# Query projection for the PEER key scores moved one trip ahead, over two alternating query buffers

A Trainium2 kernel in Tile, reviewed for correctness before it was run.

## The reference

~~~python
import math
import jax, jax.numpy as jnp
from jax import lax
import numpy as np
D_MODEL = 1024
BATCH = 1
SEQ = 512
DEPTH = 1
DEC_BATCH = 8
DEC_SEQ = 4
PAST_LEN = 4096
PAGE_SIZE = 128
MIX_WIDTH = D_MODEL
RET_WIDTH = MIX_WIDTH // 2
CONV_WIDTH = MIX_WIDTH - RET_WIDTH
RET_HEADS = 4
RET_DK = RET_WIDTH // RET_HEADS
RET_DV = RET_WIDTH // RET_HEADS
RET_CHUNK = 128
ROPE_BASE = 10000.0
CONV_K = 31
IN_WIDTH = 4 * RET_WIDTH + 2 * CONV_WIDTH
PEER_HEADS = 8
N_KEYS = 128
N_EXPERTS = N_KEYS * N_KEYS
PEER_DQ = 256
PEER_TOPK = 16
PEER_BLOCK = 128
ALPHA = (2.0 * DEPTH) ** 0.25
BETA = (8.0 * DEPTH) ** -0.25
LN_EPS = 1e-5
kernel_name = "hymba_retnet_conformer_peer_step"
def layer_norm(x, g, b):
    xf = x.astype(jnp.float32)
    mu = jnp.mean(xf, axis=-1, keepdims=True)
    var = jnp.mean(jnp.square(xf - mu), axis=-1, keepdims=True)
    y = (xf - mu) * lax.rsqrt(var + LN_EPS)
    return (y * g.astype(jnp.float32) + b.astype(jnp.float32)).astype(x.dtype)
def head_norm(x):
    xf = x.astype(jnp.float32)
    mu = jnp.mean(xf, axis=-1, keepdims=True)
    var = jnp.mean(jnp.square(xf - mu), axis=-1, keepdims=True)
    return ((xf - mu) * lax.rsqrt(var + LN_EPS)).astype(x.dtype)
def rope_tables(pos, dtype):
    inv_freq = ROPE_BASE ** (-jnp.arange(0, RET_DK, 2, dtype=jnp.float32) / RET_DK)
    ang = pos.astype(jnp.float32)[:, None] * inv_freq[None, :]
    return jnp.cos(ang)[:, None, :].astype(dtype), jnp.sin(ang)[:, None, :].astype(dtype)
def apply_rope(t, cos, sin):
    t1, t2 = t[..., : RET_DK // 2], t[..., RET_DK // 2:]
    return jnp.concatenate([t1 * cos - t2 * sin, t1 * sin + t2 * cos], axis=-1)
def retention(q, k, v, r0, log_gamma):
    b, t, h, _ = q.shape
    c = min(t, RET_CHUNK)
    n = t // c
    dt = q.dtype
    qc = q.reshape(b, n, c, h, RET_DK)
    kc = k.reshape(b, n, c, h, RET_DK)
    vc = v.reshape(b, n, c, h, RET_DV)
    i = jnp.arange(c, dtype=jnp.float32)
    rel = i[:, None] - i[None, :]
    lg = log_gamma[:, None, None]
    dmask = jnp.where(rel >= 0, jnp.exp(jnp.maximum(rel, 0.0) * lg), 0.0).astype(dt)
    decay_in = jnp.exp((i[None, :] + 1.0) * log_gamma[:, None]).astype(dt)
    decay_out = jnp.exp((c - 1.0 - i[None, :]) * log_gamma[:, None]).astype(dt)
    chunk_decay = jnp.exp(c * log_gamma)[:, None, None].astype(dt)
    scores = jnp.einsum('bnihd,bnjhd->bnhij', qc, kc) * dmask
    o_intra = jnp.einsum('bnhij,bnjhe->bnihe', scores, vc)
    kv = jnp.einsum('bnjhd,bnjhe,hj->bnhde', kc, vc, decay_out)
    def step(r, kv_n):
        return chunk_decay * r + kv_n, r
    r_final, r_prev = lax.scan(step, r0, jnp.moveaxis(kv, 1, 0))
    r_prev = jnp.moveaxis(r_prev, 0, 1)
    o_cross = jnp.einsum('bnihd,bnhde,hi->bnihe', qc, r_prev, decay_in)
    return (o_intra + o_cross).reshape(b, t, h, RET_DV), r_final
def conformer_conv(ca, cg, buf, dw_kernel, dw_bias, ln_g, ln_b):
    u = ca * jax.nn.sigmoid(cg)
    xpad = jnp.concatenate([buf, u], axis=1)
    y = lax.conv_general_dilated(
        xpad, dw_kernel[:, None, :], window_strides=(1,), padding='VALID',
        dimension_numbers=('NWC', 'WIO', 'NWC'), feature_group_count=CONV_WIDTH) + dw_bias
    y = jax.nn.silu(layer_norm(y, ln_g, ln_b))
    return y, xpad[:, -(CONV_K - 1):]
def peer(x2d, w_query, sub_keys_1, sub_keys_2, peer_u, peer_v):
    t = x2d.shape[0]
    nb = -(-t // PEER_BLOCK)
    xp = jnp.pad(x2d, ((0, nb * PEER_BLOCK - t), (0, 0))).reshape(nb, PEER_BLOCK, D_MODEL)
    def block(xb):
        q = (xb @ w_query).reshape(PEER_BLOCK, PEER_HEADS, PEER_DQ)
        q1, q2 = q[..., : PEER_DQ // 2], q[..., PEER_DQ // 2:]
        s1 = jnp.einsum('phd,hkd->phk', q1, sub_keys_1)
        s2 = jnp.einsum('phd,hkd->phk', q2, sub_keys_2)
        v1, i1 = lax.top_k(s1, PEER_TOPK)
        v2, i2 = lax.top_k(s2, PEER_TOPK)
        cand = (v1[..., :, None] + v2[..., None, :]).reshape(PEER_BLOCK, PEER_HEADS, PEER_TOPK * PEER_TOPK)
        sv, ci = lax.top_k(cand, PEER_TOPK)
        e1 = jnp.take_along_axis(i1, ci // PEER_TOPK, axis=-1)
        e2 = jnp.take_along_axis(i2, ci % PEER_TOPK, axis=-1)
        idx = e1 * N_KEYS + e2
        gate = jax.nn.softmax(sv.astype(jnp.float32), axis=-1).astype(xb.dtype)
        u = jnp.take(peer_u, idx, axis=0)
        act = jax.nn.gelu(jnp.einsum('phkd,pd->phk', u, xb), approximate=False)
        vv = jnp.take(peer_v, idx, axis=0)
        return jnp.einsum('phk,phkd->pd', gate * act, vv)
    out = lax.map(block, xp)
    return out.reshape(nb * PEER_BLOCK, D_MODEL)[:t]
def decoder_layer(x, r0, buf, cos, sin, log_gamma, w_in, b_in, dw_kernel, dw_bias,
                  conv_ln_g, conv_ln_b, w_out, ln1_g, ln1_b, w_query, sub_keys_1,
                  sub_keys_2, peer_u, peer_v, ln2_g, ln2_b):
    b, t, _ = x.shape
    proj = jnp.einsum('btd,de->bte', x, w_in) + b_in
    q, k, v, g, ca, cg = jnp.split(proj, 6, axis=-1)
    q = apply_rope(q.reshape(b, t, RET_HEADS, RET_DK), cos, sin)
    k = apply_rope(k.reshape(b, t, RET_HEADS, RET_DK), cos, sin) * (RET_DK ** -0.5)
    v = v.reshape(b, t, RET_HEADS, RET_DV)
    o, r_new = retention(q, k, v, r0, log_gamma)
    ret_out = jax.nn.silu(g) * head_norm(o).reshape(b, t, RET_WIDTH)
    conv_out, buf_new = conformer_conv(ca, cg, buf, dw_kernel, dw_bias, conv_ln_g, conv_ln_b)
    mix = jnp.einsum('bte,ed->btd', jnp.concatenate([ret_out, conv_out], axis=-1), w_out)
    x = layer_norm(ALPHA * x + mix, ln1_g, ln1_b)
    ffn = peer(x.reshape(b * t, D_MODEL), w_query, sub_keys_1, sub_keys_2, peer_u, peer_v)
    x = layer_norm(ALPHA * x + ffn.reshape(b, t, D_MODEL), ln2_g, ln2_b)
    return x, r_new, buf_new
def setup_inputs(seed: int = 0) -> dict:
    key = jax.random.key(seed)
    ks = jax.random.split(key, 24)
    def nrm(k, shape, scale):
        return jax.random.normal(k, shape, jnp.float32) * scale
    s_in = D_MODEL ** -0.5
    w_in = jnp.concatenate([
        nrm(ks[0], (DEPTH, D_MODEL, RET_WIDTH), s_in),
        nrm(ks[1], (DEPTH, D_MODEL, RET_WIDTH), s_in),
        nrm(ks[2], (DEPTH, D_MODEL, RET_WIDTH), s_in * BETA),
        nrm(ks[3], (DEPTH, D_MODEL, RET_WIDTH), s_in),
        nrm(ks[4], (DEPTH, D_MODEL, CONV_WIDTH), s_in),
        nrm(ks[5], (DEPTH, D_MODEL, CONV_WIDTH), s_in),
    ], axis=-1)
    return {
        "x_prompt": nrm(ks[6], (BATCH, SEQ, D_MODEL), 1.0),
        "x_sample": nrm(ks[7], (DEC_BATCH, DEC_SEQ, D_MODEL), 1.0),
        "state_retention": nrm(ks[8], (DEPTH, DEC_BATCH, RET_HEADS, RET_DK, RET_DV), 0.3),
        "cache_conv": nrm(ks[9], (DEPTH, DEC_BATCH, CONV_K - 1, CONV_WIDTH), 0.5),
        "w_in": w_in,
        "b_in": nrm(ks[10], (DEPTH, IN_WIDTH), 0.02),
        "dw_kernel": nrm(ks[11], (DEPTH, CONV_K, CONV_WIDTH), CONV_K ** -0.5),
        "dw_bias": nrm(ks[12], (DEPTH, CONV_WIDTH), 0.02),
        "conv_ln_g": 1.0 + nrm(ks[13], (DEPTH, CONV_WIDTH), 0.02),
        "conv_ln_b": nrm(ks[14], (DEPTH, CONV_WIDTH), 0.02),
        "w_out": nrm(ks[15], (DEPTH, MIX_WIDTH, D_MODEL), MIX_WIDTH ** -0.5 * BETA),
        "ln1_g": 1.0 + nrm(ks[16], (DEPTH, D_MODEL), 0.02),
        "ln1_b": nrm(ks[17], (DEPTH, D_MODEL), 0.02),
        "w_query": nrm(ks[18], (DEPTH, D_MODEL, PEER_HEADS * PEER_DQ), s_in),
        "sub_keys_1": nrm(ks[19], (DEPTH, PEER_HEADS, N_KEYS, PEER_DQ // 2), (PEER_DQ // 2) ** -0.5),
        "sub_keys_2": nrm(ks[20], (DEPTH, PEER_HEADS, N_KEYS, PEER_DQ // 2), (PEER_DQ // 2) ** -0.5),
        "peer_u": nrm(ks[21], (DEPTH, N_EXPERTS, D_MODEL), s_in),
        "peer_v": nrm(ks[22], (DEPTH, N_EXPERTS, D_MODEL), BETA * PEER_HEADS ** -0.5),
        "ln2_g": 1.0 + nrm(ks[23], (DEPTH, D_MODEL), 0.02),
        "ln2_b": nrm(jax.random.fold_in(key, 99), (DEPTH, D_MODEL), 0.02),
    }
def reference(x_prompt, x_sample, state_retention, cache_conv, w_in, b_in, dw_kernel,
              dw_bias, conv_ln_g, conv_ln_b, w_out, ln1_g, ln1_b, w_query, sub_keys_1,
              sub_keys_2, peer_u, peer_v, ln2_g, ln2_b):
    dt = x_prompt.dtype
    log_gamma = jnp.log(1.0 - 2.0 ** (-5.0 - jnp.arange(RET_HEADS, dtype=jnp.float32)))
    cos_p, sin_p = rope_tables(jnp.arange(x_prompt.shape[1]), dt)
    cos_s, sin_s = rope_tables(PAST_LEN + jnp.arange(x_sample.shape[1]), dt)
    bp = x_prompt.shape[0]
    yp, ys = x_prompt, x_sample
    ret_p, conv_p, ret_s, conv_s = [], [], [], []
    for l in range(DEPTH):
        params = (w_in[l], b_in[l], dw_kernel[l], dw_bias[l], conv_ln_g[l], conv_ln_b[l],
                  w_out[l], ln1_g[l], ln1_b[l], w_query[l], sub_keys_1[l], sub_keys_2[l],
                  peer_u[l], peer_v[l], ln2_g[l], ln2_b[l])
        r0 = jnp.zeros((bp, RET_HEADS, RET_DK, RET_DV), dt)
        buf0 = jnp.zeros((bp, CONV_K - 1, CONV_WIDTH), dt)
        yp, rp, cp = decoder_layer(yp, r0, buf0, cos_p, sin_p, log_gamma, *params)
        ys, rs, cs = decoder_layer(ys, state_retention[l], cache_conv[l], cos_s, sin_s, log_gamma, *params)
        ret_p.append(rp)
        conv_p.append(cp)
        ret_s.append(rs)
        conv_s.append(cs)
    return (yp, ys, jnp.stack(ret_p), jnp.stack(conv_p), jnp.stack(ret_s), jnp.stack(conv_s))
_drawn_inputs = setup_inputs
def setup_inputs(seed=0):
    import zlib
    import numpy as np
    out = dict(_drawn_inputs(seed))
    spreads = {}
    factors = {'dw_bias': 4.716,
     'conv_ln_g': 18.189,
     'conv_ln_b': 35.664,
     'ln2_g': 23.428,
     'ln2_b': 23.394}
    for name, (base, spread) in spreads.items():
        noise = np.random.default_rng([zlib.crc32(name.encode()), seed]).standard_normal(out[name].shape)
        drawn = base * np.exp(spread * noise) if base else spread * noise
        out[name] = __import__('jax').numpy.asarray(drawn.astype(out[name].dtype))
    for name, factor in factors.items():
        out[name] = (out[name] * factor).astype(out[name].dtype)
    return out
~~~

## The kernel before

This version passed the check below.

Parts that the change does not touch are left out, as marked.

~~~python
from contextlib import ExitStack
import numpy as np
import concourse.bass as bass
import concourse.tile as tile
from concourse import mybir
from concourse._compat import with_exitstack
F32 = mybir.dt.float32
F32R = mybir.dt.float32r
BF = mybir.dt.bfloat16
HF = mybir.dt.float16
I32 = mybir.dt.int32
U32 = mybir.dt.uint32
I16 = mybir.dt.int16
AF = mybir.ActivationFunctionType
OP = mybir.AluOpType
AX = mybir.AxisListType
PSUM = bass.MemoryType.PSUM
D = 1024
NP, NS = 512, 32
NT = NP + NS
SB, SQ = 8, 4
H, DH, C = 4, 128, 128
CW, CK = 512, 31
PH, NK, TK = 8, 128, 16
PAST = 4096
ALPHA = 2.0 ** 0.25
EPS = 1e-5
NR = NT - 128
NG2 = NS + 128
ND = NR - NG2
TB = 8
GS = 2.0 ** 13
KX = 48
K5 = 40
K4 = (56, 120)
UV = 4
FREE = 8
TB_AT = {30: (0, 1), 36: (1, 1), 42: (2, 2), 50: (4, 2), 88: (6, 2)}
SECOND = 34
SLOTS_BEHIND = ((7, 1), (8, 3), (10, 5), (11, 7), (13, 9))
TURNS = (24, 2.2)
TURN = (90, 92)
S_AT = 8
GATED = 116
EG = (32, 20, 44, 32)
E0S = (0, 32, 52, 96)
ROWS = [(a, TK // (a + 1)) for a in range(TK)]
NCAND = sum(n for _, n in ROWS)
def _consts():
    f = np.float32
    parts = {}
    pos = np.concatenate([np.arange(128), PAST + np.tile(np.arange(SQ), SB), np.arange(128, NP)]).astype(f)
# ... lines 53 to 75 left out
    parts["blk"] = np.tile((sb[:, None] == np.arange(SB)[None, :]) * 1.0, (H, 1))
    parts["ident"] = np.eye(128)
    parts["onesm"] = np.full((128, 128), 1.0 / CW)
    parts["eye32"] = np.tile(np.eye(32), (4, 1))
# ... lines 80 to 90 left out
GAMMA = [1.0 - 2.0 ** (-5.0 - h) for h in range(H)]
@with_exitstack
def tile_step(ctx: ExitStack, tc: tile.TileContext, a, o):
    nc = tc.nc
    V, S, T, G = nc.vector, nc.scalar, nc.tensor, nc.gpsimd
    per = ctx.enter_context(tc.tile_pool(name="per", bufs=1))
    gp = ctx.enter_context(tc.tile_pool(name="gp", bufs=3))
    gw = ctx.enter_context(tc.tile_pool(name="gw", bufs=3))
    wps, right = ExitStack(), ExitStack()
    wp = wps.enter_context(tc.tile_pool(name="wp", bufs=4, side="right", reuse_waits="tile"))
    first = ExitStack()
    sel = [first.enter_context(tc.tile_pool(name="sel", bufs=2, side="right"))]
    scratch = [sel[0]]
    dr = ctx.enter_context(tc.tile_pool(name="dr", bufs=1, space=bass.MemoryType.DRAM))
    front = ExitStack()
    gx = front.enter_context(tc.tile_pool(name="gx", bufs=1, reuse_waits="tile"))
    fe = front.enter_context(tc.tile_pool(name="fe", bufs=1, reuse_waits="tile"))
    wk = front.enter_context(tc.tile_pool(name="wk", bufs=2, reuse_waits="tile"))
    ps = front.enter_context(tc.tile_pool(name="ps", bufs=5, space=PSUM, reuse_waits="tile"))
    ps0 = front.enter_context(tc.tile_pool(name="ps0", bufs=3, space=PSUM, reuse_waits="tile"))
# ... lines 111 to 113 left out
    def mmps():
        turn[0] += 1
        return banks[turn[0] % len(banks)].tile([128, 512], F32, name="mm")
    xt_v = a["xT"]
    lead2 = gp.tile([128, 2048], F32, name="g")
    xT0 = lead2[:, 0:8 * 160].rearrange("p (k t) -> p k t", k=8)
    cst = [fe.tile([128, CONST.shape[1]], F32, name="cst"), per.tile([128, CONST2.shape[1]], F32, name="cst2")]
# ... lines 121 to 123 left out
    cols = per.tile([128, 24 + 12 + 4 * CK], F32, name="cols")
# ... lines 125 to 127 left out
    def load_w(view, c0, places=(), after=None):
        ws = []
        for q in range(2):
            w = wp.tile([128, 8, 256], F32, name="w") if not places or places[q] is None else places[q]
# ... lines 132 to 136 left out
    def load_win(blk):
        return load_w(a["w_in"], blk * 512)
    blk = fe.tile([128, 8 * (NR - NS) + 8 * NR], F32, name="blk")
    kept = [blk[:, j * 2048:(j + 1) * 2048].rearrange("p (k e) -> p k e", k=8) for j in range(3)]
# ... lines 141 to 148 left out
    def bc_row(name, src, n, pool=per, q=nc.scalar, after=None):
        t = pool.tile([128, n], F32, name=name)
# ... lines 151 to 155 left out
    def shared():
        return per.tile([128, 2 * D], F32, name="ln")
# ... lines 158 to 166 left out
    def behind(ins, other):
        tc.add_manual_dep(ins.ins, other.ins.name, mybir.DependencyInfo(
            mybir.DependencyClass.NoSync, mybir.DependencyReason.DATA), reason="order")
    def await_(ins, other):
        tc.add_manual_dep(ins.ins, other.ins.name, mybir.DependencyInfo(
            mybir.DependencyClass.Sync, mybir.DependencyReason.DATA), reason="order")
    def small(name, shape, dt=F32, bufs=2):
        return wk.tile(shape, dt, name=name, bufs=bufs)
    iot = per.tile([128, NK, 2], HF, name="iot")
# ... lines 176 to 182 left out
    row = per.tile([128, NK], BF, name="row")
    G.iota(row, pattern=[[1, NK]], base=0, channel_multiplier=0, allow_small_or_imprecise_dtypes=True)
    unit_k = per.tile([128, 2], F32, name="unit_k")
    G.memset(unit_k[:, 0:1], 1.0)
    G.memset(unit_k[:, 1:2], float(NK))
    mhalf = per.tile([128, 1], F32, name="mhalf")
    G.memset(mhalf, -0.5)
    eps_c = per.tile([128, 1], F32, name="eps_c")
# ... lines 191 to 194 left out
    def pick(name, shape, dt=F32, bufs=2):
        return sel[0].tile(shape, dt, name=name, bufs=bufs if len(sel) < 2 else 1)
    u_p = fe.tile([128, 4, CK + NP], F32, name="u_p")
    G.memset(u_p[:, :, 0:CK - 1], 0.0)
    G.memset(u_p[:, :, CK - 1 + NP:], 0.0)
    dwt = fe.tile([128, 4, 4, 8], F32, name="dwt")
# ... lines 201 to 205 left out
    u_s = fe.tile([128, 4, SB, CK - 1 + SQ], F32, name="u_s")
    Rst = fe.tile([128, H, DH], F32, name="Rst")
    def project(w, m, xT, c0, n):
        p = mmps()
        if "begun" not in steps:
# ... lines 211 to 216 left out
    def rope_steps(w, blk, xT, n, col0, outs):
        for h in range(H):
            p = project(w, h, xT, 0, n)
            b = b_col[:, blk * 4 + h:blk * 4 + h + 1]
            B = small("ropeB", [128, 416], bufs=1)[:, :n]
# ... lines 222 to 232 left out
    def glu(wcg, wca, xT, n, p0, s0=None, ms=range(4)):
        first = None
        for m in ms:
            p = project(wcg, m, xT, 0, n)
            sg = small("sg", [128, 416], bufs=1)
            ins = S.activation(sg[:, :n], p, AF.Sigmoid, bias=b_col[:, 20 + m:21 + m])
            first = first or ins
            p = project(wca, m, xT, 0, n)
            bca = b_col[:, 16 + m:17 + m]
            L = n if s0 is None else s0
# ... lines 243 to 249 left out
    def silu_gate(w, xT, n, outs, table):
        for m in range(4):
            p = project(w, m, xT, 0, n)
            b = b_col[:, 12 + m:13 + m]
            if table:
# ... lines 255 to 267 left out
    def store_u(m, L, p0):
        u_dram[m] = dr.tile([128, L + CK], F32, name=f"u_dram{m}")
# ... lines 270 to 326 left out
    def project_v(w, xT, c0, v=None):
# ... lines 328 to 331 left out
        if v is None:
            v = fe.tile([128, 512], F32, name="v", bufs=4)
        V.tensor_add(v, p, bv[0])
        return v
    def project_vs(w, xT, c0, after):
# ... lines 337 to 343 left out
        v = fe.tile([128, 512], F32, name="v", bufs=4)
# ... lines 345 to 370 left out
    def k_tokens(kT, c0):
# ... lines 372 to 375 left out
        for h in range(H):
            S.activation(kt[:, h * DH:(h + 1) * DH], pt[:, h * DH:(h + 1) * DH], AF.Copy, scale=cc("kc_p")[:, h:h + 1])
        return kt
    def scores(qT, kT, c0):
# ... lines 380 to 393 left out
    def advance(chunk, kt, v):
# ... lines 395 to 398 left out
        if chunk == 0:
            S.activation(Rst.rearrange("p h d -> p (h d)"), pk, AF.Copy)
        else:
            for h in range(H):
# ... lines 403 to 408 left out
    def retain_s(qT, kT, v, gT):
# ... lines 410 to 416 left out
        kt = small("ktok", [128, 512], bufs=1)[:, 0:DH]
        S.activation(kt, pa[:, 128:256], AF.Copy, scale=cc("kc_s"))
        yield
        sc = small("sc", [128, 512])[:, 0:128]
# ... lines 421 to 426 left out
        for b, place in ((0, states), (6, states6), (2, room[:, 0:D]), (4, room[:, D:])):
# ... lines 428 to 431 left out
            for j in range(2):
                S.activation(vx[:, j * DH:(j + 1) * DH], v, AF.Copy, scale=cc("blk")[:, b + j:b + j + 1])
                cs = slice((b + j) * SQ, (b + j + 1) * SQ)
                S.activation(qm[:, j, :, cs], qT[:, :, cs], AF.Copy)
            if b in (2, 4):
                load_states(b, r0, nc.sync)
# ... lines 438 to 441 left out
            yield
            for h0 in (0, 2):
                pks = [mmps()[:, 0:256] for _ in range(2)]
                for h, pk in zip((h0, h0 + 1), pks):
                    T.matmul(pk, kt[rows[h]], vx[rows[h]], start=True, stop=True)
                for h, pk in zip((h0, h0 + 1), pks):
                    updates.append(V.scalar_tensor_tensor(
                        r0[:, :, h], r0[:, :, h], float(GAMMA[h] ** SQ),
# ... lines 450 to 456 left out
    def caches():
# ... lines 458 to 460 left out
        t = small("on", [128, 512])
        S.activation(t[:CK - 1], p[:CK - 1], AF.Copy)
        nc.sync.dma_start(o[3][0, 0], t[:CK - 1])
        un = small("oT", [128, 128], bufs=1)
# ... lines 465 to 468 left out
        t = small("on", [128, 512])
        S.activation(t[:NS], p[:NS], AF.Copy)
        for b in range(SB):
            nc.sync.dma_start(o[5][0, b, CK - 1 - SQ:], t[b * SQ:(b + 1) * SQ])
        behind(nc.sync.dma_start(o[5][0, :, 0:CK - 1 - SQ], a["cache_conv"][0, :, SQ:]), lastk)
    def layer_norm(t, n, g, b, src=None, table=False):
        st = gw.tile([128, 2, 6], F32, name="lst", bufs=3)
        mv = gw.tile([128, 2], F32, name="lmv", bufs=3)
# ... lines 477 to 480 left out
        rs = gw.tile([128, 1], F32, name="lrs", bufs=3)
# ... lines 482 to 512 left out
    def mix_s(x1, gT, y, wo):
# ... lines 514 to 519 left out
        for j in range(4):
            c = slice(j * 256, (j + 1) * 256)
            V.scalar_tensor_tensor(x1[:NS, c], x1[:NS, c], ALPHA, p[j * NS:(j + 1) * NS, 0:256], op0=OP.mult, op1=OP.add)
    def mix_norm(x1, n, x1T, c0, src=None, after=None):
        layer_norm(x1, n, ln[0], ln[1], src)
        for q in range(2):
# ... lines 526 to 529 left out
            for k in range(4):
                mm = T.transpose(pt[:, k, :n], x1[:n, (q * 4 + k) * 128:(q * 4 + k + 1) * 128], ident[:n, :n])
                if after is not None:
                    behind(mm, after)
            S.activation(x1T[:, q * 4:q * 4 + 4, c0:c0 + n], pt[:, :, :n], AF.Copy)
    def keys_or_scratch():
        return scratch[0].tile([128, 2 * D], F32, name="keys", bufs=1)
    keys = []
    def load_keys(q=nc.scalar, after=None, pool=None):
        room = pool.tile([128, 2 * D], F32, name="keys") if pool else keys_or_scratch()
        keys[:] = [room.rearrange("p (h s k) -> p h s k", h=PH, s=2)]
        load = q.dma_start(keys[0], a["keysT"])
        if after is not None:
# ... lines 543 to 550 left out
    def key_scores(heads, sb, p0=0):
        p = mmps()
        w = heads[0][1](0).shape[1]
        for b, (h, q_of) in enumerate(heads):
            for s in range(2):
                T.matmul(p[p0 + b * w:p0 + (b + 1) * w, s * NK:(s + 1) * NK], q_of(s), keys[0][:, h, s], start=True,
                         stop=True)
        S.activation(sb.rearrange("p s k -> p (s k)"), p[p0:p0 + len(heads) * w, :2 * NK], AF.Copy)
    def retrieve(score_of, hs, n, E, gate, e0, later=None):
        nh = len(hs)
# ... lines 561 to 585 left out
        else:
            S.activation(ci[:n], cand[:n, 1], AF.Copy)
        pf = pick("pf", [128, nh, TK, 2], BF)
        V.tensor_copy(pf[:n], pu[:n].unsqueeze(3).to_broadcast([n, nh, TK, 2]))
# ... lines 590 to 618 left out
    def gather(x1, idx, gate, acc, slots):
        late = len(slots) == 128 and x1 is not x1_0
        for k in slots:
# ... lines 622 to 630 left out
            t = shared() if pool is per else pool.tile([128, 2 * D], F32, name="g")
# ... lines 632 to 636 left out
            if at >= 0:
                tc.add_manual_dep(fetch.ins, marks[at].ins.name, mybir.DependencyInfo(
                    mybir.DependencyClass.Sync, mybir.DependencyReason.DATA), reason="pace")
            act = gw.tile([128, 2], F32, name="act")
# ... lines 641 to 651 left out
            wgt = gw.tile([128, 1], F32, name="wgt")
# ... lines 653 to 655 left out
            if turn > 0:
                behind(gate_, turns[0][min(turn, len(turns[0]) - 1)])
            S.activation(wgt, act[:, 1:2], AF.Copy, scale=gate[:, k:k + 1])
            v = t[:, D:]
            if k == slots[0]:
                S.activation(acc, v, AF.Copy, scale=wgt)
            else:
                V.scalar_tensor_tensor(acc, v, wgt, acc, op0=OP.mult, op1=OP.add)
# ... lines 664 to 679 left out
    x1_0 = per.tile([128, D], F32, name="x1_0")
    x1_dram = dr.tile([NG2, D], F32, name="x1_dram")
    E0 = per.tile([128, PH, TK], F32, name="E0")
    GT0 = per.tile([128, PH, TK], F32, name="GT0")
    I0 = per.tile([128, PH * TK], I32, name="I0")
    acc0 = per.tile([128, D], F32, name="acc")
    GSP = {"s": (32, 4), "b": (128, 1)}
    Eg, GTg, Ig = {}, {}, {}
    for g, (w_, r_) in GSP.items():
        Eg[g] = per.tile([128, PH // r_, TK], F32, name=f"E{g}")
        GTg[g] = per.tile([128, PH // r_, TK], F32, name=f"GT{g}")
        Ig[g] = per.tile([128, PH // r_ * TK], I32, name=f"I{g}")
    e1T = per.tile([128, ND], F32, name="e1T")
    e1H = per.tile([128, ND], HF, name="e1H")
    e2T = per.tile([128, ND], HF, name="e2T")
    gtT = per.tile([128, 2, ND], HF, name="gtT")
    n = NR
    lead = gp.tile([128, 4, 4, 128], F32, name="g")
# ... lines 698 to 701 left out
    samples = fe.tile([128, 4, 4, NS], F32, name="samples")
# ... lines 703 to 707 left out
    W0[2] = load_w(a["w_in"], 2 * 512, [t.rearrange("p (k e) -> p k e", k=8) for t in (
        gx.tile([128, 2 * D], F32, name="g"), per.tile([128, 8 * n], F32, name="x1T")[:, 0:2 * D])])
# ... lines 710 to 727 left out
    load_keys(nc.gpsimd, lastq)
    wo = load_w(a["w_out"], 0) + load_w(a["w_out"], 512, [kept[2], None], lastq)
    x1T0 = gp.tile([128, 8, 128], F32, name="g")
    xr = fe.tile([128, D], F32, name="xr0")
# ... lines 732 to 737 left out
    scaled = per.tile([128, 128], F32, name="scaled")
    S.activation(scaled, ident, AF.Copy, scale=ALPHA)
    mix_norm(x1_0, 128, x1T0, 0, [x1_0[:, 0:512], x1_0[:, 512:]])
    g0_gates = GT0.rearrange("p h k -> p (h k)")
    advance(0, k_tokens(k0, 0), v0)
    states = fe.tile([128, D], F32, name="states")
    states6 = fe.tile([128, D], F32, name="xr0")
    for b, place in ((0, states), (6, states6)):
        behind(load_states(b, place.rearrange("p (b h e) -> p b h e", b=2, h=H)), lastk)
    xT = per.tile([128, 8, n], F32, name="x1T")
    nc.scalar.dma_start(xT[:, :, NS:], xt_v[:, :, 160:])
    x1T, xT = xT, xT[:, :, NS:]
    banks[:] = [ps0]
    led = []
    for h0 in range(0, PH, 2):
        w = load_w(a["w_query"], h0 * 256)
        qq = small("qe", [128, 4, 128], bufs=1)
        for hs in ([h0], [h0 + 1]) if h0 == 0 else ([h0, h0 + 1],):
            for h in hs:
                for s in range(2):
                    m = (h - h0) * 2 + s
                    S.activation(qq[:, m], project(w, m, x1T0, 0, 128), AF.Copy)
            retrieve(fresh(lambda h, s: qq[:, (h - h0) * 2 + s]), hs, 128, E0, GT0, hs[0],
                     led and (lambda ins: behind(ins, led[0])))
            ss = slice(hs[0] * TK, (hs[-1] + 1) * TK)
# ... lines 763 to 766 left out
    tc.cur_priority = now + 1100
    gather0 = gather(x1_0, I0, g0_gates, acc0, range(PH * TK))
    for _ in range(K5):
        next(gather0)
    tc.cur_priority = now
    first.close()
    qp = ExitStack()
    qs0 = qp.enter_context(tc.tile_pool(name="qp", bufs=1, side="right", reuse_waits="tile")).tile([128, 4, n], F32, name="qs")
    scratch[0] = right.enter_context(tc.tile_pool(name="kp", bufs=1, side="right", reuse_waits="tile"))
    def woven(large, small_):
        for _ in large:
            banks[:] = [ps0]
            next(small_, None)
            banks[:] = [ps]
        banks[:] = [ps0]
        for _ in small_:
            pass
    def later_conv(y, L, p0):
        room = [blk[:, c0:c0 + 2048] for c0 in (4096, 0, 2048, 0)]
        rows = {}
        for m in range(4):
            glu(W0[5], wca, xT, L, p0, ms=[m])
            store_u(m, L, p0)
            yield
            if m != 2:
                k = min(m, 2)
                rows[k] = tap_rows(k, L, room[k])
            if m == 0:
                taps = tap_weights(0)
            if m == 2:
                yield from conv_taps(y, 0, L, rows[0], taps)
        w = load_win(2)
        for m in range(1, 4):
            if m == 2:
                rows[3] = tap_rows(3, L, room[3])
            taps = tap_weights(m)
            vs.append(project_v(w, xT, 128 * (m - 1)))
            yield
            yield from conv_taps(y, m, L, rows[m], taps)
    banks[:] = [ps]
    r = slice(NS, n)
    wca = load_win(4)
    woven(later_conv(y[:, :, r], n - NS, 128), retain_s(qS, kS, vs[0], gS))
    for k, i in SLOTS_BEHIND:
        for dot in dots[k:]:
            behind(dot, updates[i])
    behind(placed[4], updates[1])
    banks[:] = [ps]
    rope(load_win(0), 0, xT, n - NS, 160, [(0, n - NS, qT)])
    later_keys = rope_steps(load_win(1), 1, xT, n - NS, 160, [(0, n - NS, kT)])
    wg = load_win(3)
    S.activation(y[:, :, s_], yS, AF.Copy)
    banks[:] = [ps0]
    hold(48, conv_norm(y, n, later_keys))
    ons = {}
    def before(c):
        c0 = C * (c - 1)
        return scores(qT, kT, c0), k_tokens(kT, c0)
    def retain(c, sc, kt):
        c0 = C * (c - 1)
        po = attend(c, sc, qT, vs[c], c0)
        advance(c, kt, vs[c])
        ons[c] = head_norm(po, "p", H)
    retain(1, *before(1))
    retain(2, *before(2))
    hold(49, steps["p"])
    banks[:] = [ps]
    silu_gate(wg, xT, n - NS, [(0, n - NS, gT[:, :, r])], False)
    wo = load_w(a["w_out"], 0) + load_w(a["w_out"], 512)
    S.activation(gT[:, :, s_], gS, AF.Copy)
    banks[:] = [ps, ps, ps0, ps, ps0, ps, ps, ps0]
    xrs, pms, room = {}, {}, keys_or_scratch()
    def mix_a(c0, place):
        xrs[c0] = place
        pms[c0], _ = mix_mm(gT, y, c0, wo, x1T)
    def mix_b(c0, m, after=None):
        mix_norm(xrs[c0], m, x1T, c0, pms[c0], after)
        if c0 < NG2:
            nc.sync.dma_start(x1_dram[c0:min(c0 + m, NG2)], xrs[c0][:min(m, NG2 - c0)])
    norm_rows("ln1")
    gate_heads(ons[1], gT, NS)
    third = before(3)
    mix_a(NS, room[:, 0:D])
    caches()
    retain(3, *third)
    hold(51, steps["p"])
    gate_heads(ons[2], gT, NS + C)
    wq = load_w(a["w_query"], 0, [kept[0], None])
    mix_a(NS + C, room[:, D:])
    mix_b(NS, C)
    hold(53, steps["ln"])
    xrs[0], pms[0] = fe.tile([128, D], F32, name="xr0"), None
    nc.scalar.dma_start(xrs[0][:NS], a["x"][128:128 + NS])
    mix_s(xrs[0], gT, y, wo)
    gate_heads(ons[3], gT, NS + 2 * C)
    mix_a(NS + 2 * C, fe.tile([128, D], F32, name="states"))
    mix_b(0, NS)
    mix_b(NS + C, C)
    hold(56, steps["ln"])
    pq0, known = [mmps() for _ in range(4)], NS + 2 * C
    def first_query(m, c0, c1):
        for k in range(8):
            last = T.matmul(pq0[m][:, c0:c1], wq[m // 2][:, k, (m % 2) * 128:(m % 2 + 1) * 128], x1T[:, k, c0:c1],
                            start=(k == 0), stop=(k == 7), skip_group_check=True)
        return last
    parts = [first_query(m, 0, known) for m in range(4)]
    mix_b(NS + 2 * C, C, parts[1])
    hold(58, steps["ln"])
    for m in range(4):
        first_query(m, known, n)
        S.activation(qs0[:, m], pq0[m][:, :n], AF.Copy)
    for _ in range(KX - K5):
        next(gather0)
    front.close()
    right.close()
    uvp = ctx.enter_context(tc.tile_pool(name="uvp", bufs=UV, reuse_waits="tile"))
    gap = ctx.enter_context(tc.tile_pool(name="gap", bufs=1, reuse_waits="tile"))
    GW = {2: gap.tile([128, EG[2], ND], F32, name="Ga")}
    bx = ctx.enter_context(tc.tile_pool(name="bx", bufs=1, reuse_waits="tile"))
    bsel = ctx.enter_context(tc.tile_pool(name="bsel", bufs=1))
    left = ExitStack()
    rp = left.enter_context(tc.tile_pool(name="rp", bufs=1, reuse_waits="tile"))
    sel[0] = left.enter_context(tc.tile_pool(name="sel", bufs=2))
    rk = left.enter_context(tc.tile_pool(name="rk", bufs=1, reuse_waits="tile"))
    leftp = ExitStack()
    pq = leftp.enter_context(tc.tile_pool(name="pq", bufs=4, space=PSUM, reuse_waits="tile"))
    psp = [leftp.enter_context(tc.tile_pool(name="psp", bufs=4, space=PSUM, reuse_waits="tile"))]
    banks[:] = [pq]
    def places(e, ne):
        g = max(i for i in range(4) if E0S[i] <= e)
        return GW[g][:, e - E0S[g]:e - E0S[g] + ne]
    def place(e):
        return places(e, 1)[:, 0]
    def scores_of(e, ne=1):
        sp = psp[0].tile([128, 2, ND], F32, name="sp")
        for i in range(ne):
            u = uvp.tile([128, D], F32, name="uv").rearrange("p (k e) -> p k e", k=8)
            nc.sync.dma_start(u, a["ut"][e + i])
            for k in range(8):
                mm = T.matmul(sp[:, i], u[:, k], x1T[:, k, NG2:], start=(k == 0), stop=(k == 7), skip_group_check=True)
        return (sp[:, 0:ne] if ne > 1 else sp[:, 0]), mm
    eg = rp.tile([128, 4, PH, TK], F32, name="eg")
    sb = bx.tile([128, 2 * D], F32, name="g").rearrange("p (h s k) -> p h s k", h=PH, s=2)
    ss_ = bsel.tile([128, 2, 2, NK], F32, name="ss")
    qs = {}
    q_at = lambda c0, w: lambda h, s: qs[h // 2][:, h % 2 * 2 + s, c0:c0 + w]
    DG = ((0, 128), (128, ND - 128))
    qs1 = rk.tile([128, 4, n], F32, name="qs")
    load_keys(pool=rk)
    for h0 in range(0, PH, 2):
        qs[h0 // 2] = (qs0, qs1)[h0 // 2 % 2]
        if h0:
            w = load_w(a["w_query"], h0 * 256)
            for m in range(4):
                S.activation(qs[h0 // 2][:, m], project(w, m, x1T, 0, n), AF.Copy)
        for h in (h0, h0 + 1):
            key_scores([(h, lambda s: q_at(NS, 128)(h, s))], sb[:, h])
        p0 = h0 % 4 * NS
        key_scores([(h, lambda s, h=h: q_at(0, NS)(h, s)) for h in (h0, h0 + 1)], ss_[p0:p0 + 2 * NS, h0 // 4], p0)
        if h0 % 4:
            for g, (c0, m) in enumerate(DG):
                retrieve(fresh(q_at(NG2 + c0, m)), range(h0 - 2, h0 + 2), m, eg[:, g], eg[:, 2 + g], h0 - 2)
    qp.close()
    wps.close()
    def early_keys(e0, e1):
        for e in range(e0, e1, 2):
            sp, mm = scores_of(e, 2)
            steps["scores"] = S.activation(places(e, 2), sp, AF.Gelu)
        return mm
    turned = [early_keys(*x) for x in ((E0S[2], TURN[0]), TURN)]
    for g, (c0, m) in enumerate(DG):
        ef = eg[:m, g].rearrange("p h k -> p (h k)")
        ei = rp.tile([128, 128], I32, name="ei")[:m]
        V.tensor_copy(ei, ef)
        V.tensor_scalar(ei, ei, NK - 1, None, op0=OP.bitwise_and)
        e1 = rp.tile([128, 128], F32, name="e1", bufs=2)[:m]
        V.tensor_copy(e1, ei)
        e2 = ef
        V.tensor_sub(e2, ef, e1)
        V.tensor_scalar(e2, e2, 1.0 / NK, None, op0=OP.mult)
        p = mmps().rearrange("p (q t) -> p q t", q=4)
        for q, t in enumerate((e1, e2, eg[:m, 2 + g].rearrange("p h k -> p (h k)"))):
            mm = T.transpose(p[:, q, :m], t, ident[:m, :m])
            if q == 0:
                behind(mm, turned[g])
        gr = rp.tile([128, 128], F32, name="gr", bufs=2)[:, :m]
        S.activation(gr, p[:, 2, :m], AF.Copy, scale=GS)
        cs = slice(c0, c0 + m)
        S.activation(e1T[:, cs], p[:, 0, :m], AF.Copy, scale=-1.0)
        S.activation(e1H[:, cs], p[:, 0, :m], AF.Copy)
        S.activation(e2T[:, cs], p[:, 1, :m], AF.Copy)
        for q in range(2):
            V.tensor_copy(gtT[:, q, cs], gr)
            if q < 1:
                V.tensor_sub(gr, gr, gtT[:, q, cs])
    def topk_of(g, score_of, h0, nh, n, later=None):
        retrieve(score_of, range(h0, h0 + nh), n, Eg[g], GTg[g], h0, later)
        ss = slice(h0 * TK, (h0 + nh) * TK)
        steps["listed"] = V.tensor_copy(Ig[g][:, ss], Eg[g].rearrange("p h k -> p (h k)")[:, ss])
    w_, r_ = GSP["s"]
    keys_done = early_keys(TURN[1], E0S[3])
    gbs = ExitStack()
    gb = gbs.enter_context(tc.tile_pool(name="gb", bufs=1, side="right", reuse_waits="tile"))
    GW[0] = gb.tile([128, EG[0], ND], F32, name="Gb")
    left.close()
    leftp.close()
    psp[:] = [ctx.enter_context(tc.tile_pool(name="psc", bufs=2, space=PSUM, reuse_waits="tile"))]
    pbs = ExitStack()
    pdn = [pbs.enter_context(tc.tile_pool(name="pbd", bufs=3, space=PSUM, reuse_waits="tile"))]
    sel[:] = [bsel, True]
    dw_ = ctx.enter_context(tc.tile_pool(name="dw_", bufs=3, reuse_waits="tile"))
    gc = ctx.enter_context(tc.tile_pool(name="gc", bufs=1, reuse_waits="tile"))
    GW[1] = gc.tile([128, EG[1], ND], F32, name="Gc")
    def pairs_of(x, t1):
        return x[:, t1:t1 + TB].rearrange("p (a b) -> p a b", b=2).unsqueeze(2)
    def build(bt, e0, ne, nt, ahead=False):
        def keys_of(t1):
            if ahead and t1 // TB % 3 == 2:
                A = bsel.tile([128, TB * NK], HF, name="ss")
            else:
                A = bt.tile([128, TB * NK], HF, name="A", bufs=2 if ahead else 3)
            if t1 // TB % 2:
                A = A.rearrange("p (a k b) -> p a k b", b=2, k=NK)
                V.tensor_tensor(A, iot.unsqueeze(1).to_broadcast([128, TB // 2, NK, 2]),
                                pairs_of(e1H, t1).to_broadcast([128, TB // 2, NK, 2]), op=OP.is_equal)
                return [A[:, t // 2, :, t % 2] for t in range(TB)]
            A = A.rearrange("p (t k) -> p t k", t=TB)
            for t in range(TB):
                made = S.activation(A[:, t], row, AF.Abs, bias=e1T[:, t1 + t:t1 + t + 1])
                if ahead:
                    behind(made, steps["taken"])
            made = S.activation(A, A, AF.Relu, bias=1.0, scale=-1.0)
            if ahead:
                turns[0][t1 // (2 * TB)] = made
            return [A[:, t] for t in range(TB)]
        def rows(t1):
            while ahead and len(first) * TB < min(ND, t1 + 2 * TB) or len(first) * TB <= t1:
                first.append(keys_of(len(first) * TB))
            M = bt.tile([128, TB // 2, ne, 2], HF, name="M", bufs=1)
            V.tensor_tensor(M, iot[:, e0:e0 + ne].unsqueeze(1).to_broadcast([128, TB // 2, ne, 2]),
                            pairs_of(e2T, t1).to_broadcast([128, TB // 2, ne, 2]), op=OP.is_equal)
            B = bt.tile([128, 2, TB // 2, ne, 2], HF, name="B")
            for q in range(2):
                made = V.tensor_tensor(B[:, q], M, pairs_of(gtT[:, q], t1).to_broadcast([128, TB // 2, ne, 2]), op=OP.mult)
            if ahead:
                turns[1][t1 // (2 * TB)] = made
            return first[t1 // TB], B
        unit, gate, first, ready = max(nt, TB), [], [], []
        for u in range(0, ND, unit):
            while len(ready) * TB < u + unit:
                ready.append(rows(len(ready) * TB))
            if ahead and u == 0:
                gate.append((yield))
            for t in range(u, u + unit):
                if t % nt == 0:
                    bank = pdn[0].tile([128, nt, ne if ahead else 128], F32, name="mm")
                    pt = bank[:, :, :ne]
                    if t == 0 and not ahead:
                        keep_busy(24, bank.rearrange("p t e -> p (t e)"), keys_done)
                A, B = ready[t // TB]
                for q in range(2):
                    mm = T.matmul(pt[:, t % nt], A[t % TB], B[:, q, t % TB // 2, :, t % 2], start=(q == 0),
                                  stop=(q == 1))
                    if t == q == 0 and gate:
                        behind(mm, gate[0])
                if t % nt == nt - 1:
                    while ahead and len(ready) * TB < min(ND, u + 2 * unit):
                        ready.append(rows(len(ready) * TB))
                    yield pt, slice(t - nt + 1, t + 1), mm
    def s_stage(e, n=ND):
        (sp, mm), G_ = scores_of(e), place(e)
        W = dw_.tile([128, ND], F32, name="W")
        S.activation(W[:, :n], sp[:, :n], AF.Gelu)
        if n < ND:
            S.activation(G_[:, n:], sp[:, n:], AF.Gelu)
        V.tensor_mul(G_[:, :n], G_[:, :n], W[:, :n])
        return mm
    def first_keys():
        with tc.tile_pool(name="bt", bufs=2, reuse_waits="tile") as bt:
            done, units = 0, ND // TB
            for pt, ts, mm in build(bt, 0, E0S[3], TB):
                part = lambda e0, e1: pt[:, :, e0:e1].rearrange("p t e -> p e t")
                to = lambda e0, e1: places(e0, e1 - e0)[:, :, ts]
                cuts = sorted({0, done, EG[0], E0S[2], E0S[3]})
                for e0, e1 in zip(cuts, cuts[1:]):
                    if e0 < done or e0 >= E0S[2]:
                        last = V.scalar_tensor_tensor(to(e0, e1), part(e0, e1), 1.0 / GS, to(e0, e1), op0=OP.mult,
                                                      op1=OP.mult)
                    else:
                        steps["taken"] = S.activation(to(e0, e1), part(e0, e1), AF.Copy, scale=1.0 / GS)
                while done < E0S[2] * (ts.stop // TB) // units:
                    s_stage(done, ts.stop)
                    done += 1
                if ts.stop == S_AT:
                    topk_of("s", lambda h: ss_[:, h], 0, PH // r_, 128, lambda ins, last=last: behind(ins, last))
        return last
    def last_keys():
        with tc.tile_pool(name="bt", bufs=2, reuse_waits="tile") as bt:
            b = build(bt, E0S[3], EG[3], 16, True)
            next(b)
            got = b.send((yield))
            while got:
                pt, ts, _ = got
                S.activation(GW[3][:, :, ts], pt.rearrange("p t e -> p e t"), AF.Copy, scale=1.0 / GS)
                yield
                got = next(b, None)
    def v_row(e):
        vt = uvp.tile([128, D], F32, name="uv")
        nc.sync.dma_start(vt, a["uv"][e * NK:(e + 1) * NK, D:])
        return vt
    def v_products(e, vt, b, qs=(0, 1)):
        W = place(e)
        return [T.matmul(pB[b][q], W[:, b * 128:(b + 1) * 128], vt[:, q * 512:(q + 1) * 512], start=False,
                         stop=(e == NK - 1), skip_group_check=True) for q in qs]
    def v_stage(e):
        vt = v_row(e)
# ... lines 1083 to 1085 left out
    def phases():
# ... lines 1087 to 1093 left out
        gd = ctx.enter_context(tc.tile_pool(name="gd", bufs=1, side="right", reuse_waits="tile"))
        GW[3] = gd.tile([128, EG[3], ND], F32, name="Gd")
# ... lines 1096 to 1112 left out
        last = None
        for b, qs in ((0, (0, 1)), (1, (0,)), (1, (1,))):
            for e, vt in ends:
                ps_ = v_products(e, vt, b, qs)
                if last is not None:
                    for p in ps_:
# ... lines 1119 to 1130 left out
    def fetched():
        def room():
            return gp.tile([128, 2 * D], F32, name="g")[:, :D]
# ... lines 1134 to 1136 left out
        x1s = per.tile([128, D], F32, name="x1_0")
        for b in range(r_):
            nc.scalar.dma_start(x1s[b * w_:(b + 1) * w_], x1_dram[0:w_])
        ac = per.tile([128, D], F32, name="acc")
        for k, _ in enumerate(gather(x1s, Ig["s"], GTg["s"].rearrange("p h k -> p (h k)"), ac, range(PH // r_ * TK))):
            lists_b(k)
            yield
        norm_rows("ln2")
        t = room()
        for b in range(1, r_):
            S.activation(t[:w_], ac[b * w_:(b + 1) * w_], AF.Copy)
            behind(V.tensor_add(ac[:w_], ac[:w_], t[:w_]), steps["listed"])
        finish(x1s, [ac[:, 0:512], ac[:, 512:]], NS, [(0, NS, o[1].rearrange("b i d -> (b i) d"))], t, False, nc.sync)
        yield
        x1b = per.tile([128, D], F32, name="x1_0")
        nc.scalar.dma_start(x1b, x1_dram[NS:NG2])
        ac = per.tile([128, D], F32, name="acc")
# ... lines 1154 to 1164 left out
    pdn[0] = ctx.enter_context(tc.tile_pool(name="pdn", bufs=2, space=PSUM, reuse_waits="tile"))
    pacc = ctx.enter_context(tc.tile_pool(name="pacc", bufs=1, space=PSUM, reuse_waits="tile"))
    pB = [[pacc.tile([128, 512], F32, name=f"pB{b}{q}") for q in range(2)] for b in range(2)]
    for b in range(2):
        for q in range(2):
            residual(pB[b][q], x1T, range(q * 4, q * 4 + 4), NG2 + b * 128)
    gx2.append(ctx.enter_context(tc.tile_pool(name="gx2", bufs=1, reuse_waits="tile")))
    run((phases(), 1), (fetched(), 1))
    for b in range(2):
        t = gp.tile([128, 2 * D], F32, name="g")[:, :D]
# ... lines 1175 to 1178 left out
_OUTS = [((1, 512, 1024), 'float32'), ((8, 4, 1024), 'float32'), ((1, 1, 4, 128, 128), 'float32'),
         ((1, 1, 30, 512), 'float32'), ((1, 8, 4, 128, 128), 'float32'), ((1, 8, 30, 512), 'float32')]
def layouts(inputs):
# ... lines 1182 to 1189 left out
    arr = {
        "x": x, "xT": x.T.reshape(8, 128, NT).transpose(1, 0, 2), "consts": CONST, "consts2": CONST2, "cols": np.concatenate(per_col, 1),
        "w_in": blocks(i["w_in"][0]), "w_out": blocks(i["w_out"][0]), "w_query": blocks(i["w_query"][0]),
        "b_in": i["b_in"], "ln1_g": i["ln1_g"], "ln1_b": i["ln1_b"], "ln2_g": i["ln2_g"], "ln2_b": i["ln2_b"],
        "keysT": keys.transpose(3, 0, 1, 2), "state_retention": i["state_retention"],
# ... lines 1195 to 1199 left out
def kernel(**inputs):
# ... lines 1201 to 1204 left out
    for name, v in layouts(inputs).items():
        arrays[f"in_{name}_dram"] = v
        args[name] = nc.dram_tensor(f"in_{name}_dram", v.shape, mybir.dt.from_np(v.dtype), kind="ExternalInput").ap()
    outs = []
    for n, (shape, dtype) in enumerate(_OUTS):
        dt = mybir.dt.from_np(np.dtype(dtype))
        outs.append(nc.dram_tensor(f"out_{n}_dram", shape, dt, kind="ExternalOutput").ap())
# ... lines 1212 to 1216 left out
~~~

## The change

The loop over head pairs projects queries, scores them against the sub-keys for three groups of tokens, and picks the top experts for one of them. The change software-pipelines it: each trip loads the next pair's `w_query` block and projects it before scoring its own pair. The next pair's matmuls and PSUM copies can then run beside this pair's scoring and selection. The two existing buffers `qs0` and `qs1` alternate, so no memory is added.

~~~diff
--- before.py
+++ after.py
@@ -913,13 +913,13 @@
     DG = ((0, 128), (128, ND - 128))
     qs1 = rk.tile([128, 4, n], F32, name="qs")
     load_keys(pool=rk)
     for h0 in range(0, PH, 2):
-        qs[h0 // 2] = (qs0, qs1)[h0 // 2 % 2]
-        if h0:
-            w = load_w(a["w_query"], h0 * 256)
+        qs.update({h0 // 2: (qs0, qs1)[h0 // 2 % 2], h0 // 2 + 1: (qs1, qs0)[h0 // 2 % 2]})
+        if h0 + 2 < PH:
+            w = load_w(a["w_query"], (h0 + 2) * 256)
             for m in range(4):
-                S.activation(qs[h0 // 2][:, m], project(w, m, x1T, 0, n), AF.Copy)
+                S.activation(qs[h0 // 2 + 1][:, m], project(w, m, x1T, 0, n), AF.Copy)
         for h in (h0, h0 + 1):
             key_scores([(h, lambda s: q_at(NS, 128)(h, s))], sb[:, h])
         p0 = h0 % 4 * NS
         key_scores([(h, lambda s, h=h: q_at(0, NS)(h, s)) for h in (h0, h0 + 1)], ss_[p0:p0 + 2 * NS, h0 // 4], p0)
~~~

## The check

The check is the build for the chip, then a run in the instruction-level simulator with its race detector on. The run must end, and the outputs must be finite and agree with the reference within bounds. The ways it can end:

A. it passes
B. a data race: two accesses to the same memory (SBUF, PSUM or DRAM) that nothing orders, a PSUM bank conflict among them
C. a semaphore race: a wait that different increments can meet, or an increment or clear that is not ordered with a wait and can change what the wait sees
D. deadlock or hang: instructions wait on each other for ever, whether the build finds the cycle, the simulator stops, or the run times out
E. NaN or inf turns up in an output or on the way
F. wrong values: finite, but they differ from the reference by more than the check allows
G. a read of memory that was never written or still holds another tile's data, or an access out of bounds
H. the build refuses the kernel: no space, an operand or instruction that the hardware rules do not allow, or a check of the builder such as low-precision accumulation
I. the chip stops the program with an error

## The review, before the run

**Buffer map per trip (pair = `h0 // 2`).**
- On entry, `qs0` holds pair 0, written by `first_query` and `S.activation(qs0[:, m], pq0[m][:, :n], AF.Copy)`.
- `h0=0`: `qs[0]=qs0`, `qs[1]=qs1`. Pair 1 is projected into `qs1`, and heads 0 and 1 are scored from `qs0`. This is right.
- `h0=2`: the index is 1, so `qs[1]=qs1` and `qs[2]=(qs1, qs0)[1]=qs0`. Pair 2 (heads 4, 5) is projected into `qs0` at the top of the trip.
- `h0=4`: `qs[2]=qs0`, `qs[3]=qs1`. Pair 3 is projected into `qs1`.
- `h0=6`: no load; `qs[3]=qs1`.

**Who still reads `qs0` at `h0=2`.** The two `key_scores` calls of this trip read heads 2 and 3 from `qs1`, which is right. The trip then enters `if h0 % 4:` and runs `retrieve(fresh(q_at(NG2 + c0, m)), range(h0 - 2, h0 + 2), ...)`, covering heads 0 to 3.

`q_at` resolves `qs[h // 2]` when called. For heads 0 and 1 it gives `qs[0]`, still `qs0`. In program order all four `S.activation(qs[h0 // 2 + 1][:, m], ...)` copies have by then replaced pair 0 with pair 2, over all `n` columns.

The old code kept pairs 0 and 1 together through this trip and wrote pair 2 only at `h0=4`, after the retrieval. Retrieval spans two pairs, so a third live pair needs a third buffer, or the projection must come after `retrieve`.

**Does ordering save it?** No. Tile tracks hazards in the order the code writes them. The copy into `qs0` waits for the head 0 and 1 score matmuls of `h0=0`, and the later retrieval waits for the copy. Everything is synchronised, so the race detector has nothing to report. The retrieval reads initialised, finite, wrong data.

**Size of the error.** The direct group is `ND = 416 - 160 = 256` tokens, prompt rows 256 to 511. For these rows heads 0 and 1 score the queries of heads 4 and 5 against their own keys, so `eg[:, g]` and `eg[:, 2 + g]` get unrelated experts and gates.

One head contributes roughly sqrt(sum g²)·rms(gelu)·0.21, about 0.04 per element. Replacing two heads gives about 0.09 against a pre-norm rms near 1.2, or about 7%. `ln2_g` is scaled by 23.4, so the output error is around 1.7 per element over half of `yp`. A kernel that splits gates into two fp16 parts is not aiming at a bound that loose.

**The second retrieval (`h0=6`).** It reads `qs[2]=qs0` (pair 2) and `qs[3]=qs1` (pair 3). This is right. Pair 3's write to `qs1` at `h0=4` follows the heads 2 and 3 reads of `h0=2`.

**The other two groups.** `sb` and `ss_` are filled by each trip's own `key_scores` from the current pair, always intact. Samples and prompt rows 128 to 255 are right, as is `x1_0`, handled earlier through `qq`.

**Weights.** Loads are still three, at columns 512, 1024 and 1536; the guard `h0 + 2 < PH` stops before 2048. Each takes two of the four `wp` slots, as before.

**PSUM.** Each `project` and `key_scores` takes one `mmps()` tile from `pq` (4 bufs) and a ScalarE copy drains it. The change reorders them and adds none, so no slot cycle appears.

**Space and lifetime.** No new tiles. `qp.close()` and `left.close()` remain after the last reads.

**NaN and bounds.** Wrong queries still yield expert ids below 128 per key and finite softmax gates. The `n`-column slices are unchanged.

**Least trust:** the projection into `qs[2]` at `h0=2`, ahead of a retrieval that still needs `qs[0]` in the same buffer.

Chances: A 3%, B 1%, C 0.5%, D 2%, E 0.5%, F 91%, G 1%, H 0.5%, I 0.5%.

Forecast: F

## The result

The version gave wrong values.

~~~text
output 0 (1, 512, 1024): relative error 4.310e-02 (under 2e-2 is asked for); farthest at (0, 443, 309): -36.98946762084961 for -22.608755111694336
output 1 (8, 4, 1024): relative error 1.509e-06 (under 2e-2 is asked for); farthest at (4, 0, 454): 27.91588592529297 for 27.91568374633789
output 2 (1, 1, 4, 128, 128): relative error 3.359e-06 (under 2e-2 is asked for); farthest at (0, 0, 3, 2, 49): 0.1346043348312378 for 0.13455425202846527
output 3 (1, 1, 30, 512): relative error 5.091e-07 (under 2e-2 is asked for); farthest at (0, 0, 5, 282): 1.2726484537124634 for 1.2726508378982544
output 4 (1, 8, 4, 128, 128): relative error 1.161e-05 (under 2e-2 is asked for); farthest at (0, 0, 0, 2, 24): 0.13959679007530212 for 0.1397317349910736
output 5 (1, 8, 30, 512): relative error 2.023e-07 (under 2e-2 is asked for); farthest at (0, 6, 29, 340): -1.5678012371063232 for -1.5677978992462158
~~~

## Why

The fault is the pair of lines `qs.update({h0 // 2: (qs0, qs1)[h0 // 2 % 2], h0 // 2 + 1: (qs1, qs0)[h0 // 2 % 2]})` and `S.activation(qs[h0 // 2 + 1][:, m], project(w, m, x1T, 0, n), AF.Copy)`. Both stand above a retrieval that still needs the buffer being filled. There are two query buffers, but the retrieval spans two pairs, so a retrieving trip that first projects ahead needs three.

The order of events:
- Before the loop, `S.activation(qs0[:, m], pq0[m][:, :n], AF.Copy)` puts pair 0 (heads 0 and 1) in `qs0`.
- `h0=0`: pair 1 is projected into `qs1`. Heads 0 and 1 are scored from `qs0` into `sb` and `ss_`. `h0 % 4` is 0, so nothing is retrieved.
- `h0=2`: the index is 1, so `qs[2]` is `qs0`. The four copies replace pair 0 with pair 2, over all `n` columns.
- Later in the same trip, `retrieve(fresh(q_at(NG2 + c0, m)), range(h0 - 2, h0 + 2), ...)` covers heads 0 to 3. `q_at` looks up `qs[h // 2]`, and `qs[0]` is still `qs0`. Heads 0 and 1 therefore score the queries of heads 4 and 5.
- `h0=4` and `h0=6`: pair 3 goes to `qs1`, free by then, and heads 4 to 7 are right.

The old code wrote pair 2 at the top of `h0=4`, after that retrieval.

The hazard checks have nothing to object to. The reads follow the writes in code order and Tile orders them. Pair 2 goes into the same `qs0` tile, made once, so the bytes belong to no other tile during the loop.

The tool's figures agree. Only output 0 is out of bounds. The retrieval concerns columns `NG2:`, which are prompt rows 256 to 511, and the farthest element is in row 443. Output 1 stays at 1.509e-06 because samples take their scores through `ss_`, filled each trip from the current pair. Outputs 2 to 5 do not pass through these scores. If the measure is a root-mean-square ratio, 4.310e-02 over 512 rows is about 6.1e-02 over the 256 affected ones, near the review's 7%.

No repair is shown. The smallest is to move the whole `if h0 + 2 < PH:` block below the `if h0 % 4:` block (not run). Pair 2 would then enter `qs0` after heads 0 to 3 are retrieved, and pair 3 would enter `qs1` after its last reader. By the code this cures the fault, but it restores the old code order and so gives up the head start.

To keep part of it, project ahead only on trips that do not retrieve, `h0=0` and `h0=4`, and place pair 2's projection after the retrieval of `h0=2` (not run). To keep all of it, use a third buffer of 4 × 416 × 4 = 6,656 bytes per partition (not run). What is printed does not show whether it fits.

The guard `h0 + 2 < PH` and the column offset `(h0 + 2) * 256` are correct and have nothing to do with the failure.

The evidence does not settle the error row by row, nor the check's exact measure. The bodies of `fresh` and most of `retrieve` are left out, though the retrieval of heads 0 to 3 calls both after the overwrite.

## On a chip

Yes: the chip would compute the same wrong experts and gates for heads 0 and 1 of prompt rows 256 to 511, with no error, because the overwrite precedes the read in the program's own order. This rests on the code; no run on a chip is shown.

## The review in hindsight

The review was right in both cause and letter. The deciding step was to write down, trip by trip, which pair each buffer held, and then to ask who still read `qs0` at `h0=2` beyond that trip's own `key_scores`. Reading `range(h0 - 2, h0 + 2)` against the late lookup `qs[h // 2]` showed that pair 0 was still live.

It also saw why no race would be reported, and that `sb` and `ss_` keep the other groups right. Output 1 at 1.509e-06 bears out the sample group. Its size estimate, 7% over half the rows, is about 5% overall; the tool reported 4.310e-02.

One step was weaker: the tightness of the check was inferred from the kernel splitting its gates into two fp16 parts, which does not establish a bound. The estimate was only about two and a half times the 2e-2 asked for, so that inference mattered.

## What to carry to other kernels

When a producer is moved a trip earlier over alternating buffers, list every reader of each buffer up to its last one, including readers that run only on some trips and reach back to earlier trips. Count the values live at once: a consumer spanning two trips plus one trip of lookahead written above it needs three buffers. Dependency tracking follows code order, so an overwrite written above its reader is synchronised faithfully and shows up as wrong values, not as a race.
